# A change to a kernel

A Trainium2 kernel in Tile. Each change is traced through the code before it is run; then its result is given, and at the end why.

## The inputs

From the reference program:

~~~python
D_MODEL = 1024
BATCH = 1
SEQ = 256
DEPTH = 2
CTX_LEN = 256
GRID_W = 64
N_MIXERS = 2
D_FF = 4 * D_MODEL
S5_GROUP_CH = 16
S5_GROUPS = D_MODEL // S5_GROUP_CH
S5_STATE = 64
S5_DT_MIN = 1e-3
S5_DT_MAX = 1e-1
GDN_KEY_HEADS = 8
GDN_VALUE_HEADS = 16
GDN_HEAD_DIM = 128
GDN_QK_DIM = GDN_KEY_HEADS * GDN_HEAD_DIM
GDN_V_DIM = GDN_VALUE_HEADS * GDN_HEAD_DIM
GDN_CHUNK = 64
GDN_CONV = 5
GDN_IN_DIM = 2 * GDN_QK_DIM + 2 * GDN_V_DIM + 4 * GDN_VALUE_HEADS
N_S5_LAYERS = (DEPTH + 1) // 2
N_GDN_LAYERS = DEPTH // 2
NORM_EPS = 1e-6
kernel_name = 'hybrid_s5_gated_deltanet_dit'
~~~

The reference program's inputs, by name, type and shape:

~~~text
x: float32 [1, 256, 1024]
c: float32 [1, 1024]
ctx: float32 [1, 256, 1024]
c_ctx: float32 [1024]
ada_w: float32 [2, 1024, 6144]
ada_b: float32 [2, 6144]
norm1_w: float32 [2, 1024]
norm2_w: float32 [2, 1024]
mlp_w1: float32 [2, 1024, 4096]
mlp_w2: float32 [2, 4096, 1024]
s5_lam_re: float32 [1, 2, 64, 64]
s5_lam_im: float32 [1, 2, 64, 64]
s5_log_dt: float32 [1, 2, 64]
s5_b_re: float32 [1, 2, 64, 64, 16]
s5_b_im: float32 [1, 2, 64, 64, 16]
s5_c_re: float32 [1, 2, 64, 16, 64]
s5_c_im: float32 [1, 2, 64, 16, 64]
s5_d: float32 [1, 1024]
s5_w_glu: float32 [1, 1024, 2048]
gdn_w_in: float32 [1, 1024, 6208]
gdn_conv_w: float32 [1, 5, 4096]
gdn_a_log: float32 [1, 2, 16]
gdn_dt_bias: float32 [1, 2, 16]
gdn_onorm_w: float32 [1, 128]
gdn_w_out: float32 [1, 2048, 1024]
final_norm_w: float32 [1024]
~~~

## The kernel

This version passes the check below. Parts that the changes do not touch are left out, as marked.

~~~python
from contextlib import ExitStack
import numpy as np
import concourse.bass as bass
import concourse.tile as tile
from concourse import mybir
from concourse._compat import with_exitstack
F32 = mybir.dt.float32
F32R = mybir.dt.float32r
F16 = mybir.dt.float16
BF16 = mybir.dt.bfloat16
AF = mybir.ActivationFunctionType
OP = mybir.AluOpType
class Clock:
# ... lines 14 to 25 left out
        self.ticks, self.turn, self.first, self.fresh = {}, {}, {}, []
# ... lines 27 to 31 left out
    def region(self, ap):
        lo = ap.offset
        if len(ap.ap):
            row = ap.ap[0][0]
            lo = lo % row if row > 0 and str(ap.space) != "MemoryType.DRAM" else 0
        hi = a = lo
        for st, n in ap.ap[1:]:
# ... lines 39 to 41 left out
    def access(self, ap):
        T = ap.tensor
# ... lines 44 to 46 left out
        if T.name not in self.slot:
# ... lines 48 to 54 left out
    def ready(self, ap):
        t = self.access(ap)
        lo, hi = self.region(ap)
# ... lines 58 to 61 left out
    def later(self, ap, eng):
        t = 0.0
        lo, hi = self.region(ap) if eng != "tensor" else (0, 1 << 30)
        for L in (self.wr, self.rd):
# ... lines 66 to 69 left out
    def probe(self, eng, ready, cost=0.03):
        G = self.gaps.setdefault(eng, [])
# ... lines 72 to 76 left out
    def place(self, eng, ready, cost):
        G = self.gaps.setdefault(eng, [])
# ... lines 79 to 89 left out
    def done(self, ap, t, write, eng=None, start=0.0):
# ... lines 91 to 93 left out
        if write:
            lo, hi = self.region(ap)
# ... lines 96 to 104 left out
    def follow(self, start, ins):
        L, late = self.log, start - self.window
# ... lines 107 to 264 left out
        self.gen, self.prio, self.after, self.eng = gen, prio, [a for a in after if a], eng
        self.end, self.ready, self.gate = None, 0.0, None
        self.held = False
def drive(clock, tasks, grain=0.25, until=None):
    live = [t for t in tasks if t.end is None]
    while live and not (until and all(t.end is not None for t in until)):
# ... lines 271 to 321 left out
def host_layout(i):
# ... lines 323 to 333 left out
    def rows(v):
# ... lines 335 to 377 left out
class K:
    def __init__(self, ctx, tc, ins, outs):
        self.tc, self.nc, self.I, self.O = tc, Timed(tc), ins, outs
# ... lines 381 to 383 left out
        self.row = self.pool(ctx, "row", 2)
# ... lines 385 to 391 left out
    def pool(self, ctx, name, bufs, **kw):
        return ctx.enter_context(self.tc.tile_pool(name=name, bufs=bufs, **kw))
    def bank(self, name, tag="bank", **kw):
        return self.ps.tile([128, 512], F32, name=name, tag=tag, **kw)
    def pin(self, ins):
        return self.tc.keep_in_program_order(ins)
    def rpow(self, ss, n, scale):
        nc = self.nc
        m = self.row.tile([128, n], F32, name="ms")
        nc.vector.tensor_scalar(m, ss, scale, EPS, op0=OP.mult, op1=OP.add)
# ... lines 402 to 409 left out
        nc.scalar.activation(th, cc, AF.Tanh, scale=0.5)
# ... lines 411 to 452 left out
        row = pool.tile([128, 512], F32, name="arow", tag="adab", bufs=1)
# ... lines 454 to 466 left out
    def ada_steps(self, l, b, pool):
        ld, mm = self.ada_load(l, b), self.ada(l, b, pool)
# ... lines 469 to 477 left out
    def s5_powers(self, lam):
        nc = self.nc
        W = 64
# ... lines 481 to 488 left out
        def tt(a, b, op, o=None):
# ... lines 490 to 529 left out
        sn, cs, sh = t(), t(), t()
        nc.scalar.activation(sn, ang, AF.Sin)
        nc.scalar.activation(cs, carg, AF.Sin)
        nc.scalar.activation(sh, ang, AF.Sin, scale=0.5)
# ... lines 534 to 564 left out
        x1 = tt(tt(mr2, lr, OP.mult), tt(ai, li, OP.mult), OP.add)
        V.tensor_tensor(eb[:, 0, 0], x1, rd, op=OP.mult)
        x2 = tt(tt(ai, lr, OP.mult), tt(mr2, li, OP.mult), OP.subtract)
# ... lines 568 to 580 left out
    def expand(self, out, src, b, signs):
        nc = self.nc
        for comp in range(2):
            n = (0, 3, 1, 2)[signs[comp]]
            for g2 in range(2):
                o = out[:, comp].rearrange("p l d (h g) -> p l d h g", h=2)[:, :, :, g2]
                m = src[:, :, comp].rearrange("p l (d b g) -> p l d b g", d=2, b=8)[:, :, :, b]
                first, last = comp == 0 and g2 == 0, comp == 1 and g2 == 1
                nc.tensor.matmul(o, self.sel[:, g2, 64 * n:64 * n + 128], m, start=first, stop=last, skip_group_check=True)
    def s5_x(self):
        self.X = [p.tile([128, 2, 2, 32, 32], F32, name=f"X{s}") for s, p in enumerate((self.mid, self.long))]
# ... lines 592 to 619 left out
    def s5_w(self, b):
# ... lines 621 to 625 left out
        for d in range(2):
            yield from self.Wslots.take()
            tmp = self.bank("wtmp", "scan", bufs=1).rearrange("p (g t c) -> p g t c", g=8, t=4)
            W = self.W[b, d] = E.tile([128, 8, 8, 16], F32, name="W", bufs=NW)
            self.mul_bc(nc.vector, W, tmp, eb[:, :, :, d], bc[:, :, d], d == 0)
            nc.scalar.copy(W0[:, d, 0:8], W[:, :, 7 if d == 0 else 0])
# ... lines 632 to 634 left out
    def s5_in(self, b):
        nc = self.nc
        for d in range(2):
            Sin = []
            for q in range(2):
# ... lines 640 to 644 left out
                nc.scalar.copy(s.rearrange("p a b -> p (a b)"), tp)
# ... lines 646 to 653 left out
            for ri in range(2):
                for gi in range(4):
                    for g2 in range(2):
                        g8 = g2 * 4 + gi
                        nc.tensor.matmul(xv[64 * g2:64 * g2 + 64, ri, gi], Sin[g2][:, gi, ri * 64:ri * 64 + 64],
                                         self.U[:, 8 * b + g8], start=(ri == 0 and gi == 0), stop=(ri == 1 and gi == 3),
                                         skip_group_check=True)
            C, L = [x[:, :, d, :, 4 * b:4 * b + 4].rearrange("p r c g -> p r g c") for x in self.X]
            if d == 0:
                nc.scalar.copy(C[:, :, :, 1:32], xv[:, :, :, 0:31])
                nc.scalar.copy(L, xv[:, :, :, 31:63])
            else:
                nc.scalar.copy(C[:, :, :, 0:31], xv[:, :, :, 1:32])
                nc.scalar.copy(L[:, :, :, 0:31], xv[:, :, :, 33:64])
                nc.scalar.copy(L[:, :, :, 31:32], xv[:, :, :, 0:1])
# ... lines 669 to 674 left out
    def s5_v(self, b, Vv, eng, late):
        nc = self.nc
        dve = eng is nc.vector
# ... lines 678 to 685 left out
        nc.scalar.activation(C0, bc[:, 0], AF.Identity, scale=self.nsg)
# ... lines 687 to 695 left out
    def s5_k(self, p, late):
# ... lines 697 to 700 left out
        for e in range(2):
# ... lines 702 to 704 left out
            for gg in range(2):
                for n in range(5):
                    for q in range(4):
# ... lines 708 to 712 left out
                        nc.tensor.matmul(sp[32 * q:32 * q + 32, gg * 240 + c0 * 16:gg * 240 + c1 * 16], l, r,
                                         start=gg == 0 and n == 0, stop=gg == 1 and n == 4, skip_group_check=True)
            self.Cslots.give()
            nc.scalar.copy(strip[:, e], sp[:, 0:480])
# ... lines 717 to 728 left out
        for e in range(2):
            b = 2 * p + e
            yp = self.bank("yl")
            for s in range(2):
                for gg in range(2):
                    for q in range(4):
                        o = 256 * s + 128 * gg
                        nc.tensor.matmul(yp[32 * q:32 * q + 32, o:o + 128], self.U[:, 8 * b + 2 * q + gg, 32 * s:32 * s + 32],
                                         Kt[:, q, e, gg], start=s == 0 and gg == 0, stop=s == 1 and gg == 1, skip_group_check=True)
            nc.scalar.copy(self.yT[:, b], yp)
# ... lines 739 to 741 left out
    def s5_xn(self):
        nc = self.nc
        flat = [x.rearrange("p a b c d -> p (a b c d)") for x in self.X]
# ... lines 745 to 756 left out
        for s in range(2):
            for t in range(2):
                nc.scalar.activation(xn[:, :, s, t], xt[:, s, t].rearrange("p (g c) -> p g c", c=16), AF.Identity,
                                     scale=r[:, 2 * s + t:2 * s + t + 1])
# ... lines 761 to 764 left out
        nc.gpsimd.memset(self.X[0][:, :, 0, 0], 0.0)
        nc.gpsimd.memset(self.X[0][:, :, 1, 31], 0.0)
        yield
    def s5_u(self, pool):
# ... lines 769 to 781 left out
        nc.scalar.copy(md.rearrange("p a g s -> p a s g"), mp[:, 0:256].rearrange("p (a s g) -> p a s g", a=2, s=2))
# ... lines 783 to 790 left out
    def s5_scan(self, lo, hi):
        V = self.nc.vector
        for n in range(lo, hi):
            def at(n, swap=False):
                v = self.X[n // 32][:, :, :, 0]
                rs, ds, cs = v.ap[1][0], v.ap[2][0], 32
                n = n % 32
                return bass.AP(tensor=v.tensor, offset=v.offset + cs * n + (rs if swap else 0),
                               ap=[list(v.ap[0]), [-rs if swap else rs, 2], [ds + cs * (31 - 2 * n), 2], [1, 32]])
# ... lines 800 to 806 left out
    def s5_out(self, b, s):
        nc = self.nc
        Hs = self.late.tile([128, 2, 2, 4, 32], F32, name="Hs", bufs=NHS)
        for ri in range(2):
            for g2 in range(2):
                src = self.X[s][g2 * 64:g2 * 64 + 64, ri, :, :, 4 * b:4 * b + 4].rearrange("p d c g -> p d g c")
                (nc.vector.tensor_copy if (s and g2) else nc.scalar.copy)(Hs[ri * 64:ri * 64 + 64, :, g2], src)
# ... lines 814 to 817 left out
        cols = slice(256 * s, 256 * s + 256)
        if s == 0:
            nc.tensor.matmul(yp[:, 0:256], self.ident, self.yT[:, b, cols], start=True, stop=False, skip_group_check=True)
        for gg in range(2):
            for d in range(2):
                for q in range(4):
                    g8 = 2 * q + gg
                    nc.tensor.matmul(yp[32 * q:32 * q + 32, gg * 128:gg * 128 + 128], Hs[:, d, g8 // 4, g8 % 4], fl(Vv[:, d, g8]),
                                     start=s == 1 and gg == 0 and d == 0, stop=gg == 1 and d == 1, skip_group_check=True)
# ... lines 827 to 834 left out
        if s == 0:
            while self.scanned < min(63, 45 + 3 * b):
                yield HOLD
            self.pin(nc.vector.transpose(self.yT[:, b, cols], t))
# ... lines 839 to 862 left out
class Stream:
    def __init__(self, k, eng):
        self.k, self.eng, self.todo, self.out = k, eng, [], []
    def pull(self, n=1, pin=False):
        for src, shape in self.todo[:n]:
            self.out.append(self.k.wsplit(src, shape, self.eng, pin))
# ... lines 869 to 873 left out
class K2(K):
    def wsplit(self, src, shape, eng, pin=False):
# ... lines 876 to 879 left out
        lo = self.wr.tile([128, 1024], F32R, name="wlo", tag="wlo", bufs=self.nlo)
        ops = [nc.scalar.copy(hi, raw), eng.tensor_tensor(lo, raw, hi.bitcast(F32), op=OP.subtract)]
        if pin:
            for i in ops:
                self.pin(i)
        v = lambda t: t.rearrange("p (a b) -> p a b", a=shape[0])
        return v(hi), v(lo)
    def mm3(self, out, lh, ll, rh, rl, first, last, pin=False):
        for n, (l, r) in enumerate(((lh, rh), (lh, rl), (ll, rh))):
            i = self.nc.tensor.matmul(out, l, r, start=first and n == 0, stop=last and n == 2)
            if pin:
                self.pin(i)
    def gate_bcast(self, l, vec, streams, scale, gates, name, tag=None, pool=None, row=None, late=False):
        nc = self.nc
        b, h = divmod(vec, 2)
        row = row if row is not None else (pool or gates).tile([128, 512], F32, name=name + "r", **(dict(tag="Hs" if pool is self.late else "hf", bufs=2) if pool else {}))
        nc.sync.dma_start(row, self.arow[l, b])
        out = {}
        for s in streams:
            sel = (C_SELX, C_SELC)[s]
            g = out[s] = gates.tile([128, 1024], F32, name=f"{name}{s}", **(dict(tag=name) if pool else {}))
            for jj in range(2):
# ... lines 902 to 905 left out
                if late:
                    self.pin(i)
                    self.pin(nc.scalar.mul(o, ps, scale))
                else:
                    nc.vector.tensor_scalar(o, ps, scale, None, op0=OP.mult)
# ... lines 911 to 917 left out
    def split_out(self, h, hi, lo, eng):
        self.nc.scalar.copy(hi, h)
        eng.tensor_tensor(lo, h, hi.bitcast(F32), op=OP.subtract)
    def cols(self, h, dt, s):
        return h[:, :, dt] if s is None else h[:, s, dt]
# ... lines 923 to 932 left out
    def norm_cols(self, pool, tp, x, dg, mod, s, out, t, half, eng, acts=(1, 3)):
        nc = self.nc
        hf = pool.tile([128, 4, 128], F32, name="hf", bufs=2)
        for q in range(4):
            o, c = tp[:, q * 128:q * 128 + 128], slice((4 * half + q) * 128, (4 * half + q) * 128 + 128)
            if dg is None:
                nc.tensor.transpose(o, x[:, c], self.ident)
            else:
                nc.tensor.matmul(o, x[:, c], dg, start=q == 0, stop=q == 3, skip_group_check=True)
        for q in range(4):
            a, b = [m[:, s, 4 * half + q:4 * half + q + 1] for m in mod]
            if q in acts:
                nc.scalar.activation(hf[:, q], tp[:, q * 128:q * 128 + 128], AF.Identity, scale=a, bias=b)
# ... lines 946 to 956 left out
    def w_split(self, blocks):
        nc = self.nc
        for _, shape, *dst in blocks:
# ... lines 960 to 965 left out
            hi, lo = dst or [self.wr.tile([128, 1024], F32R, name=n, tag=n, bufs=self.nhi) for n in ("whi", "wlo")]
            nc.scalar.copy(hi, raw)
            n = 4 if self.loeng[0] is self.loeng[1] is nc.gpsimd else 2
            for j in range(n):
                h = slice(j * 1024 // n, (j + 1) * 1024 // n)
                self.loeng[2 * j // n].tensor_tensor(lo[:, h], raw[:, h], hi[:, h].bitcast(F32), op=OP.subtract)
            self.wslot.give()
            (self.wout if dst else self.wq).append([t.rearrange("p (a b) -> p a b", a=shape[0]) for t in (hi, lo)])
# ... lines 974 to 979 left out
    def y_split(self, s, b):
        nc = self.nc
        cols = slice(256 * s, 256 * s + 256)
        src = self.yT[:, b, cols].rearrange("p (t c) -> p t c", t=8)
        nat = lambda v: v[:, b, cols].rearrange("p (c t) -> p t c", t=8)
        nc.scalar.copy(nat(self.yh), src)
        nc.vector.tensor_tensor(nat(self.yl), src, nat(self.yh).bitcast(F32), op=OP.subtract)
        self.ysplit.add((s, b))
        yield
    def glu(self, s, pool):
# ... lines 990 to 992 left out
        for cg in range(4):
            ps = [self.bank("glu") for _ in range(2)]
            for blk in range(4):
# ... lines 996 to 998 left out
                for j in range(2):
                    dt = 2 * blk + j
                    for i in range(2):
                        sl = slice(256 * s + i * 128, 256 * s + i * 128 + 128)
# ... lines 1003 to 1007 left out
            for i in range(2):
                th = self.gl.tile([128, 256], F32, name="gth", bufs=2)
                nc.scalar.activation(th, ps[i][:, 256:512], AF.Tanh, scale=0.5)
                m = self.gl.tile([128, 256], F32, name="gm", bufs=2)
                nc.vector.scalar_tensor_tensor(m, th, 1.0, ps[i][:, 0:256], op0=OP.add, op1=OP.mult)
                cs = slice(cg * 256, cg * 256 + 256)
                x = self.xr[2 * s + i][:, cs]
                nc.gpsimd.tensor_tensor(m, m, g1[:, cs], op=OP.mult)
                nc.vector.tensor_tensor(x, x, m, op=OP.add)
    def mlp(self, pool, hh, hl, xr, gate, order, done):
# ... lines 1018 to 1021 left out
        def second(g, h1):
            h1h, h1l = h1
            ws = self.stream.get(4)
            for t in order:
                for dh in range(2):
                    ps = self.bank("w2")
                    for ft in range(4):
                        wh, wl = ws[ft]
                        sl = slice(t * 128, t * 128 + 128)
                        cs = slice(dh * 512, dh * 512 + 512)
                        self.mm3(ps, h1h[:, ft, sl], h1l[:, ft, sl], wh[:, 0, cs], wl[:, 0, cs], ft == 0, ft == 3, nt == 2 and g == 7)
                    a = pool.tile([128, 512], F32, name="ma", bufs=2)
                    nc.vector.tensor_tensor(a, ps, gate[t][:, cs], op=OP.mult)
                    (nc.gpsimd if g < 7 else nc.vector).tensor_tensor(xr[t][:, cs], xr[t][:, cs], a, op=OP.add)
# ... lines 1036 to 1039 left out
        for g in range(8):
# ... lines 1041 to 1044 left out
            def first(ft, s):
                if ft not in banks:
                    banks[ft] = self.bank("w1")
                fs = slice(ft * 128, ft * 128 + 128)
                o = banks[ft] if s is None else banks[ft][:, 256 * s:256 * s + 256]
# ... lines 1050 to 1052 left out
            if g == 0 and nt == 4:
                for ft in range(4):
                    first(ft, 0)
            for ft in range(4):
                first(ft, 0 if nt == 2 else 1 if g == 0 else None)
# ... lines 1058 to 1063 left out
                nc.vector.tensor_tensor(h1l[:, ft], sq, h1h[:, ft].bitcast(F32), op=OP.subtract)
                self.stream.pull(1, g == 0 and nt == 2)
                next(self.filler, 0)
            if prev is not None:
# ... lines 1068 to 1070 left out
    def half_squares(self, xt, room, ss, h):
        c = slice(512 * h, 512 * h + 512)
# ... lines 1073 to 1078 left out
    def final(self, pool, xl, t):
# ... lines 1080 to 1083 left out
        for h in range(2):
            c = slice(512 * h, 512 * h + 512)
# ... lines 1086 to 1089 left out
        for h in range(2):
            c = slice(512 * h, 512 * h + 512)
            if h == 0:
                nc.scalar.activation(y[:, c], z[:, c], AF.Identity, scale=r)
# ... lines 1094 to 1096 left out
def s5_phase(ctx, k):
    nc = k.nc
    with ExitStack() as cs:
        ck, ce = ExitStack(), ExitStack()
        k.ps = cs.enter_context(k.tc.tile_pool(name="ps5", bufs=4, space=bass.MemoryType.PSUM))
        k.mid = mid = k.pool(ck, "mid", 1, side="right")
        k.long = k.pool(cs, "long", 1)
# ... lines 1104 to 1110 left out
        def ecs(b):
# ... lines 1112 to 1120 left out
            nc.scalar.copy(k.ec[b].rearrange("p a b c d -> p (a b c d)"), p)
# ... lines 1122 to 1128 left out
        T = Task
# ... lines 1130 to 1159 left out
        more = [(0, 1), (0, 2)]
# ... lines 1161 to 1171 left out
        for b, after in ((0, []), (1, []), (2, []), (3, [0]), (4, [1]), (7, [2])):
# ... lines 1173 to 1185 left out
        k.late = k.pool(cs, "late", 1, reuse_waits="tile")
# ... lines 1187 to 1221 left out
M_INC, M_U, M_A, M_ID, M_OFF, M_G, NCONST2 = 0, 128, 256, 896, 960, 1024, 1026
NPR, NT, NQK, NCH, NHI, NRB, LZ = 1, 2, 4, 3, 2, 3, 2
NEARLY = 10
MS = (0, 1, 1, 0, 2, 3, 3, 2)
GDN0 = 803.4465179647354
def host_consts2():
    c = np.zeros((128, NCONST2), np.float32)
    p = np.arange(128) % 64
    J, I = p[:, None], np.arange(64)[None, :]
    for d in range(2):
        c[:, M_INC + 64 * d:M_INC + 64 * d + 64] = np.where((I >= J, I <= J)[d], 0.0, NEG)
# ... lines 1233 to 1239 left out
    c[:, M_ID:M_ID + 64] = I == J
# ... lines 1241 to 1249 left out
class K3(K2):
    def gdn_init(self, pool):
        nc, V, G = self.nc, self.nc.vector, self.nc.gpsimd
        P = self.g = pool
        c2 = self.c2 = P.tile([128, NCONST2], F32, name="c2")
        nc.sync.dma_start(c2, self.I["consts2"])
        self.cw = P.tile([128, 32, 5], F32, name="cw")
        nc.sync.dma_start(self.cw, self.I["conv"])
        self.onh = P.tile([128, 1], F32, name="on")
        nc.sync.dma_start(self.onh, self.I["onorm"])
        self.pp, self.npp = [], 0
        for n in range(2):
            t = P.tile([128, 524], F32, name=f"pp{n}")
            self.pin(G.memset(t, 0.0))
            self.pp.append(t)
        self.id16 = P.tile([128, 64], F16, name="id16")
        self.pin(G.tensor_copy(self.id16, c2[:, M_ID:M_ID + 64]))
        self.idm2 = P.tile([128, 128], F16, name="idm2")
        self.pin(G.tensor_scalar(self.idm2, self.ident, -2.0, None, op0=OP.mult))
        self.id1k = P.tile([128, 64], F32, name="id1k")
        self.pin(G.tensor_scalar(self.id1k, c2[:, M_ID:M_ID + 64], 1024.0, None, op0=OP.mult))
        V.tensor_scalar(self.cw, self.cw, 0.5, None, op0=OP.mult)
        V.tensor_scalar(self.onh, self.onh, 0.5, None, op0=OP.mult)
# ... lines 1273 to 1279 stand in the diff
        self.wslot, self.hslot, self.wq = Slots(4), Slots(NHI), []
        self.cslot, self.fslot = Slots(2), Slots(2)
        self.pslots, self.nproj = [Slots(NPR), Slots(1)], 0
# ... lines 1283 to 1289 stand in the diff
        return bass.AP(tensor=v.tensor, offset=v.offset, ap=[list(v.ap[0]), [2 * ms, 2], [-ms, 2], [1, n]])
    def gdn_gates(self, tmp, o):
        nc, V, G = self.nc, self.nc.vector, self.nc.gpsimd
        P, c2 = self.g, self.c2
        gc = tmp.tile([128, 2], F32, name="gc")
        nc.sync.dma_start(gc, self.I["gcol"])
        ps, slot = o.pop("ps"), o.pop("slot")
        room = iter(("ub0", "ub1", "ub0", "ub1", "ub0", "ub1", "N", "N"))
        def t():
            tag = next(room)
            return (self.gb.tile([128, 512], F32, name="gt", tag=tag) if tag == "N" else
                    self.gw.tile([128, 512], F32, name="gt", tag=tag, bufs=NRB))
# ... lines 1302 to 1306 left out
        nc.scalar.activation(e, a, AF.Exp, scale=-1.0)
# ... lines 1308 to 1322 left out
        self.pin(nc.scalar.activation(ea, gc[:, 1:2], AF.Exp))
# ... lines 1324 to 1326 left out
        V.tensor_tensor(co, gs, ea, op=OP.subtract)
# ... lines 1328 to 1332 left out
        for d in range(2):
            r = slice(64 + 32 * d, 96 + 32 * d)
            G.memset(m[r], 1.0)
            G.memset(m[r, (0 if d == 0 else 63):512:64], 0.0)
# ... lines 1337 to 1349 left out
        for k in range(8):
            for d in range(2):
                c = k if d == 0 else (3 - k if k < 4 else 11 - k)
                last = c * 64 + (63 if d == 0 else 0)
                o = k * 32 + d * 16
                nc.tensor.matmul(lp[:, o:o + 16], GR[64:128, last:last + 1].to_broadcast([64, 128]),
                                 self.ident[64:128, 64 + 32 * d:64 + 32 * d + 16], start=(k == 0 and d == 0), stop=(k == 7 and d == 1),
                                 skip_group_check=True)
# ... lines 1358 to 1361 left out
        self.gp = P.tile([128, 4, 2, 16], F32, name="gpn")
        V.tensor_tensor(self.gp, gt[:, :, 1, :, 0:16], gt[:, :, 0, :, 0:16], op=OP.subtract)
        self.egl = P.tile([128, 8, 2, 16], F32, name="egl")
# ... lines 1365 to 1367 left out
        self.egs = P.tile([128, 4, 2, 16], F32, name="egs")
        self.vsc = P.tile([128, 4, 2, 16], F32, name="vsc")
        pr = lambda x: x.rearrange("p (a b) h -> p a b h", a=2)
        glv = gl.rearrange("p (k e) d h -> p k e d h", e=2)
        for par in range(2):
            h = slice(64 * par, 64 * par + 64)
            for eo in range(2):
# ... lines 1375 to 1377 left out
                V.tensor_tensor(pr(self.vsc[h, :, eo]), pr(glv[h, :, eo, d]), src(self.gp), op=OP.subtract)
        nc.scalar.activation(self.egs, self.egs, AF.Exp)
        nc.scalar.activation(self.vsc, self.vsc, AF.Exp)
        self.egs = self.egs.rearrange("p a b h -> p (a b) h")
        self.neg = P.tile([128, 8, 16], F32, name="neg")
        G.tensor_scalar(self.neg, self.egs, -1.0, None, op0=OP.mult)
        self.vsc = self.vsc.rearrange("p a b h -> p (a b) h")
        yield
    def gdn_proj(self, streams, out):
# ... lines 1387 to 1392 left out
        ps = self.bank("proj", "pr", bufs=NPR) if slot is self.pslots[0] else self.cb[-self.pslots.index(slot)]
        for n, s in enumerate(streams):
            o = ps if s is None else ps[:, 256 * s:256 * s + 256] if len(streams) > 1 else ps[:, 0:256]
# ... lines 1396 to 1402 left out
    def conv_silu(self, st, ct, lat_only, out):
# ... lines 1404 to 1414 left out
        if not lat_only:
            nc.scalar.copy(pp[:, 2:258], ps[:, 0:256])
        nc.scalar.copy(latv(pp), seg(ps[:, 0:256] if lat_only else ps[:, 256:512]))
        slot.give()
        a, b = (260 if lat_only else 2), 522
        nc.scalar.activation(acc[:, a:b], pp[:, a:b], AF.Identity, scale=w(2))
# ... lines 1421 to 1436 left out
    def post_qk(self, p, q, st, ps):
        nc, V = self.nc, self.nc.vector
        W = self.gw
        nb, name = (4, 2)[q], "kq"[q]
# ... lines 1441 to 1447 left out
        for b in range(nb):
            nc.tensor.transpose(tp[:, b * 128:b * 128 + 128], fc[:, b * 128:b * 128 + 128], self.ident)
        kn = st[name + "n"] = W.tile([128, nb, 128], F32, name=name + "n", bufs=1 if q else NQK)
        nc.scalar.copy(kn.rearrange("p a b -> p (a b)"), tp[:, 0:nb * 128])
# ... lines 1452 to 1454 left out
        ss = W.tile([128, nb], F32, name=name + "ss")
        rs = W.tile([128, nb], F32, name=name + "rs")
        sq = W.tile([128, 128], F32, name="sq", bufs=1)
        for b in range(nb):
            nc.scalar.activation(sq, kn[:, b], AF.Square, accum_out=ss[:, b:b + 1])
        V.tensor_scalar(ss, ss, EPS, None, op0=OP.add)
        nc.gpsimd.tensor_tensor(rs, ss, self.mhalf[:, 0:nb], op=OP.pow)
# ... lines 1462 to 1464 left out
        for b in range(nb):
            nc.scalar.activation(kn[:, b], kn[:, b], AF.Identity, scale=rs[:, b:b + 1])
        yield
        tp = self.tr("kTp")
        for b in range(nb):
            nc.tensor.transpose(self.placed(tp[:, b // 2 * 256:b // 2 * 256 + 256], b % 2), kn[:, b], self.ident)
        kt = st[name + "t"] = W.tile([128, 2 * nb, 64], F32, name=name + "t", bufs=NQK)
        nc.scalar.copy(kt.rearrange("p a b -> p (a b)"), tp[:, 0:nb * 128])
        yield
    def prep_kk(self, p, st):
        nc, V = self.nc, self.nc.vector
        W = self.gw
        kt, qt = st["kt"], st["qt"]
        kk = self.tr("kk")
        for m in range(4):
            for par in range(2):
                c, h = 2 * m + par, slice(64 * par, 64 * par + 64)
                nc.tensor.matmul(kk[h, m * 64:m * 64 + 64], kt[:, c], kt[:, c], start=m == 0, stop=False, skip_group_check=True)
        for m in range(2, 4):
            for par in range(2):
                c, h = 2 * m + par, slice(64 * par, 64 * par + 64)
                nc.tensor.matmul(kk[h, 128 + m * 64:192 + m * 64], kt[:, c], qt[:, c - 4], start=False, stop=m == 3, skip_group_check=True)
        kks = st["kks"] = W.tile([128, 4, 64], F32, name="kks")
        V.tensor_tensor(kks, kk[:, 0:256].rearrange("p (a b) -> p a b", a=4), self.c2[:, M_OFF:M_OFF + 64].unsqueeze(1).to_broadcast([128, 4, 64]), op=OP.mult)
        kqs = st["kqs"] = W.tile([128, 2, 64], F32, name="kqs")
        nc.scalar.copy(kqs.rearrange("p a b -> p (a b)"), kk[:, 256:384])
        yield
    def post_v(self, p, h2, st, ps):
        nc, V = self.nc, self.nc.vector
        W = self.gw
# ... lines 1495 to 1497 left out
        vs = st["vs", h2] = W.tile([128, 4, 128], F32, name=f"vs{h2}", bufs=NRB)
# ... lines 1499 to 1501 left out
        nc.scalar.copy(vs, t.rearrange("p (a b) -> p a b", a=4))
        self.fslot.give()
        yield
    def post_z(self, p, h2, st, ps):
        nc, V = self.nc, self.nc.vector
        z, slot = ps.pop("ps"), ps.pop("slot")
        zs = st["zs", h2] = self.gw.tile([128, 256], F32, name=f"zs{h2}")
        th = self.gw.tile([128, 256], F32, name="zth", bufs=1)
        nc.scalar.activation(th, z[:, 0:256], AF.Tanh, scale=0.5)
        V.scalar_tensor_tensor(zs, th, 1.0, z[:, 0:256], op0=OP.add, op1=OP.mult)
        slot.give()
        yield
    def gdn_t(self, p, d, st):
        nc, V, G = self.nc, self.nc.vector, self.nc.gpsimd
        W, B, c2 = self.gw, self.gb, self.c2
        tb = lambda name: self.bank(name, f"t{d}", bufs=1)
        B8 = lambda x: x.rearrange("p (c i) -> p c i", i=64)
# ... lines 1519 to 1563 stand in the diff
            up = tb("up")
            quad(up, A, U)
            U = B.tile([128, 512], F16, name="U", tag=f"U{d}")
            nc.scalar.copy(U, up)
            yield
        tp = tb("tp")
        quad(tp, U, self.id16)
        T0 = B.tile([128, 512], F16, name="T0", tag=f"T{d}", bufs=1)
# ... lines 1572 to 1579 stand in the diff
        yield
        wp = tb("wp")
        quad(wp, E, U)
        U1 = B.tile([128, 512], F16, name="U1", tag=f"T{d}", bufs=1)
        V.scalar_tensor_tensor(U1, wp, 1.0 / 1024, U, op0=OP.mult, op1=OP.add)
        yield
        wp = tb("wp")
        quad(wp, E, U1)
        u = W.tile([128, 512], F32, name=f"ub{d}", bufs=NRB)
        V.scalar_tensor_tensor(u, wp, 1.0 / 1024, U, op0=OP.mult, op1=OP.add)
        st["ub", d] = B42(u)
        yield
    def gdn_chain(self, p, h2, st):
        nc, V = self.nc, self.nc.vector
        W = self.gw
        kt, qt, kn, vs = st["kt"], st["qt"], st["kn"], st["vs", h2]
        x = (2 * p + h2) % NCH
        ks, *kv = self.cp[x]
        vp = ks
        hd = 2 * p + h2
        col = lambda x, n: x[:, n, hd:hd + 1]
        new = lambda name, shape, bufs=1: W.tile(shape, F32, name=f"{name}{x}", bufs=bufs)
        mm = lambda o, l, r: nc.tensor.matmul(o, l, r, start=True, stop=True, skip_group_check=True)
        S = None
        for n in range(8):
            cs = (n, 3 - n if n < 4 else 11 - n)
            rows = [slice(64 * (c % 2), 64 * (c % 2) + 64) for c in cs]
            ms, lat = MS[n], n >= 4
            if S is None:
                r0 = vs[:, ms]
            else:
                for d in range(2):
                    mm(ks[rows[d]], kt[:, cs[d]], S[:, d])
                r0 = new("r0", [128, 128])
                V.scalar_tensor_tensor(r0, ks, col(self.neg, n), vs[:, ms], op0=OP.mult, op1=OP.add)
                if lat:
                    qs = self.tr("qs")[:, 0:128]
                    for d in range(2):
                        mm(qs[rows[d]], qt[:, cs[d] - 4], S[:, d])
                yield
            for d in range(2):
# ... lines 1621 to 1628 stand in the diff
            if lat:
                oa = oacc[:, ms - 2]
                if n < 6:
                    nc.scalar.activation(oa, qs, AF.Identity, scale=col(self.egs, n))
                else:
                    V.scalar_tensor_tensor(oa, qs, col(self.egs, n), oa, op0=OP.mult, op1=OP.add)
                vn = new("vn", [128, 128])
# ... lines 1636 to 1654 stand in the diff
                                               op0=OP.mult, op1=OP.add)
                S = Sn
                yield
            if lat:
                op = self.tr("op")[:, 0:128]
                for d in range(2):
                    mm(op[rows[d]], st["ibd", d][rows[d], cs[d] // 2 - 2, h2], vn[rows[d]])
                V.tensor_tensor(oa, oa, op, op=OP.add)
                yield
    def gdn_read(self, p, st, heads=(0, 1), keep=None):
        nc, V = self.nc, self.nc.vector
        W = self.gw
        n = len(heads)
        oss = W.tile([128, n, 2], F32, name="oss")
        on = W.tile([128, n, 2, 128], F32, name="onb", bufs=1)
# ... lines 1670 to 1675 left out
        for i, h2 in enumerate(heads):
            for m in range(2):
                nc.scalar.activation(on[:, i, m], st["o", h2][:, m], AF.Identity, scale=orr[:, 2 * i + m:2 * i + m + 1])
            self.oslot[(2 * p + h2) % NCH].give()
# ... lines 1680 to 1684 left out
        for i, h2 in enumerate(heads):
            yo = W.tile([128, 256], F32, name="yo", bufs=1)
            V.scalar_tensor_tensor(yo, t[:, 256 * i:256 * i + 256], self.onh, st["zs", h2], op0=OP.mult, op1=OP.mult)
            if keep is None:
# ... lines 1689 to 1693 left out
    def o_split(self, o, room=(("cacc", 2), ("cth", 2))):
        oh, ol = [self.gw.tile([128, 256], F32R, name=n, tag=t, bufs=b) for n, (t, b) in zip(("oh", "ol"), room)]
        self.nc.scalar.copy(oh, o)
        self.oeng.tensor_tensor(ol, o, oh.bitcast(F32), op=OP.subtract)
# ... lines 1698 to 1700 left out
    def gdn_out(self, h, keep):
# ... lines 1702 to 1712 left out
            o = self.gw.tile([128, 256], F32, name="of", tag="fc")
# ... lines 1714 to 1717 left out
        for t in range(2):
            sl = slice(t * 128, t * 128 + 128)
# ... lines 1720 to 1726 left out
    def gdn_result(self, pool, sc, h1):
        nc, V = self.nc, self.nc.vector
        row = lambda name, n: self.row.tile([128, n], F32, name=name, bufs=2)
        cols = lambda dh: slice(dh * 512, dh * 512 + 512)
        m = {}
        def gated(t, dh):
            x = m[t, dh] = pool.tile([128, 512], F32, name="wom", bufs=4)
            self.pin(V.tensor_tensor(x, self.wo[2 * t + dh], self.g3[:, cols(dh)], op=OP.mult))
        def added(t, dh):
            x = self.xl[t][:, cols(dh)]
            self.pin(V.tensor_tensor(x, x, m[t, dh], op=OP.add))
            self.half_squares(self.xl[t], xn[t], ss[t], dh)
        def root(t):
            nc.gpsimd.tensor_tensor(r[t], ms[t], self.mhalf[:, 0:1], op=OP.pow)
# ... lines 1741 to 1744 left out
        ss, ms, r = [row("ss2", 2) for _ in range(2)], [row("ms1", 1) for _ in range(2)], [row("rstd1", 1) for _ in range(2)]
        pin = lambda t, i: None if t else self.pin(i)
        mean = lambda t, dh: pin(t, self.half_mean(ss[t], ms[t], dh))
# ... lines 1748 to 1759 left out
        for half in range(2):
            for t in range(2):
                tp = self.bank("ntp", f"t{t}", bufs=1) if half else self.cb[t]
                self.norm_cols(pool, tp, self.xl[t], dg[t], (sc, self.mcol[1][:, 3]), 0, h1, t, half,
                               V, ((3,), (1, 3))[half])
                if half == t == 0:
                    mean(1, 0)
                    mean(1, 1)
                    root(1)
                    diag(1)
    def tail_init(self, hp, end):
        self.xl = [end.tile([128, 1024], F32, name=f"xl{t}") for t in range(2)]
        for t in range(2):
            self.nc.sync.dma_start(self.xl[t], self.xd[t])
        yield
# ... lines 1775 to 1784 stand in the diff
        st, blocks, pj, tasks, o = [dict() for _ in range(8)], [], [], [], {}
        ago = lambda L, n: L[-n] if len(L) >= n else []
        tt, ch, rd, zz, fl, qq = [], [], [], [], [], []
        keep, self.oeng = {}, self.nc.gpsimd
        def proj(src, cols, prio, out):
            blocks.append((src, (8, 128)))
            pj.append(T(self.gdn_proj(cols, out), prio, pj[-1:], "tensor"))
            tasks.append(pj[-1])
            return pj[-1]
        def queries(p):
            x = {}
            j = proj(I["w_in"][p], lat, 4, x)
            qq.append(T(self.post_qk(p, 1, st[p], x), 3, [j] + ago(ch, NQK), "scalar"))
            tasks.append(qq[-1])
        def gates(p):
            zz.append([])
            for h2 in range(2):
                x = {}
                j = proj(I["w_in"][8 + 2 * p + h2], lat, 4, x)
                zz[p].append(T(self.post_z(p, h2, st[p], x), 3, [j] + ago(rd, 2), "scalar"))
            tasks.extend(zz[p])
        def read(p):
            if p < 7:
                rd.append([T(self.gdn_read(p, st[p]), 2, ch[p] + zz[p], "gpsimd")])
            else:
                rd.append([T(self.gdn_read(p, st[p], (h2,), keep), 2, [ch[p][h2], zz[p][h2]] + rd[p - 1], "gpsimd") for h2 in range(2)])
            tasks.extend(rd[p])
        kq = []
        def keys(p):
            x = {}
            j = proj(I["w_in"][24 + p], full, 4, x)
            kq.append(T(self.post_qk(p, 0, st[p], x), 3, [j] + ago(ch, NQK), "scalar"))
            tasks.append(kq[-1])
        def gate():
            j = proj(I["w_gate"], (1, 0), 0, o)
            g.append(T(self.gdn_gates(tmp, o), 0, [j], "vector"))
            g.append(j)
        g = []
        for c in "qqg":
            {"q": lambda: queries(len(qq)), "k": lambda: keys(len(kq)), "g": gate}[c]()
        g, j = g
        def alone():
# ... lines 1827 to 1834 stand in the diff
                keys(p)
            k = kq[p]
            if len(qq) <= p:
                queries(p)
            kk = T(self.prep_kk(p, st[p]), 3, [k, qq[p]] + ago(tt, 2), "tensor")
            v = []
            for h2 in range(2):
# ... lines 1842 to 1848 stand in the diff
            tasks += [kk] + v + tt[p] + ch[p]
            if p >= LZ:
                if p > LZ:
                    gates(p - LZ)
                read(p - LZ)
        for p in range(8 - LZ, 8):
            gates(p)
            read(p)
        blocks += [(I["w_out"][h], (2, 512)) for h in range(16)]
        wo = [pj[-1]]
        for h in range(16):
            wo.append(T(self.gdn_out(h, keep), 5, wo[-1:] + (rd[7][h - 14:h - 13] if h > 13 else rd[h // 2]) + tt[7], "tensor"))
        tasks += wo[1:]
        self.wout = []
        tasks += [T(self.w_load(blocks), 0, [], "sync"), T(self.w_split(blocks), 3, [], "scalar")]
# ... lines 1864 to 1866 left out
        tasks = drive(self.clock, tasks, until=tt[7] + pj)
# ... lines 1868 to 1874 left out
        tasks.append(T(self.tail_init(hp, new("end")), 4, [], "sync"))
        self.clock.window = 1.0
        drive(self.clock, tasks)
# ... lines 1878 to 1882 left out
def tile_backbone(ctx, tc, *args):
# ... lines 1884 to 1886 left out
    I = ins
# ... lines 1888 to 1892 left out
    cp = ctx.enter_context(ExitStack())
    k.ps = cp.enter_context(k.tc.tile_pool(name="ps0", bufs=5, space=bass.MemoryType.PSUM, reuse_waits="tile"))
# ... lines 1895 to 1927 left out
    cp.close()
    cp = ctx.enter_context(ExitStack())
    k.ps = cp.enter_context(k.tc.tile_pool(name="ps1", bufs=1, space=bass.MemoryType.PSUM, reuse_waits="tile"))
# ... lines 1931 to 1940 left out
    with ExitStack() as c2:
# ... lines 1942 to 1945 left out
        cp.close()
# ... lines 1947 to 1973 left out
~~~

## The check

Each version is built for the chip and then run in the instruction-level simulator with its race detector on. The run must end, and the outputs must be finite and agree with the reference within bounds. A version can fail by a data race, a semaphore race, a deadlock, NaN or inf, wrong values, a read of memory that it has not written, or a refusal by the build. The simulator fills memory that was never written with NaN and refuses most reads of bytes that still belong to an earlier tile. Tile gives a tile its slot at its first write; tiles of one tag take their slots in the order in which the code first writes them, while other ready work may be reordered; a deadlock over slots is found when the kernel is built. The race detector takes semaphore waits and drains, with what follows from them, as order. Queue order serves between TensorE's matmuls and transposes, except in the row-tile case below; on another engine it does not order a compute instruction's write after an earlier compute instruction's read, whatever the distance. It also counts as data races, when nothing orders them, two engines on one PSUM bank and 32-partition quadrant, reads included; two matmuls from different row tiles of one tiling mode into one bank and quadrant; and two Pool instructions in which different Q7 cores both read or both write the same 16 partitions, the cores being counted from each operand's start partition. A wait on an engine's compute instruction covers its earlier compute instructions. Most reads of SBUF or PSUM bytes last written under another tensor's name are refused, padding included.

## Change 1, to the kernel above

~~~diff
--- before.py
+++ after.py
@@ -1273,7 +1273,7 @@
         self.nb, self.lo = [], []
         for n in range(2):
             for L, name in ((self.nb, "nb"), (self.lo, "lo")):
-                L.append(P.tile([128, 8, 128], F16, name=f"{name}{n}"))
+                L.append(P.tile([128, 512], F16, name=f"{name}{n}"))
         self.cb = [self.bank(f"c{n}", f"c{n}", bufs=1) for n in range(3)]
         self.cp = [(b[:, 0:128], b[:, 128:256], b[:, 256:384]) for b in self.cb] + [tuple(b[:, 384:512] for b in self.cb)]
         self.nhi, self.loeng = NHI, (G, V)
@@ -1283,7 +1283,7 @@
         self.oslot = [Slots(1) for _ in range(NCH)]
         self.v2 = []
         for x in range(NCH):
-            self.v2.append([P.tile([128, 2, 128], F32, name=f"v2{x}{n}") for n in range(2)])
+            self.v2.append([P.tile([128, 128], F32, name=f"v2{x}{n}") for n in range(2)])
     def swapped(self, x, h, d, n):
         v = x[h, 1, d]
         ms = x.ap[1][0]
@@ -1519,45 +1519,44 @@
         B42 = lambda x: x.rearrange("p (m h i) -> p m h i", m=4, h=2)
         mask = lambda n: c2[:, n:n + 64].unsqueeze(1).to_broadcast([128, 8, 64])
         halves = [slice(0, 64), slice(64, 128)]
+        quarters, two = [slice(0, 256), slice(256, 512)], [slice(0, 4), slice(4, 8)]
         X = B.tile([128, 512], F32, name="X")
         for h in halves:
             src = bass.AP(tensor=self.grd.tensor, offset=self.grd.offset + (8 * d + p) * 1024 + 2 * h.start,
                           ap=[[0, 64], [256, 4], [1, 128]])
             nc.sync.dma_start(X[h].rearrange("p (m e) -> p m e", m=4), src)
         yield
-        G.tensor_tensor(B8(X), B8(X), mask(M_INC + 64 * d), op=OP.add)
+        for b in two:
+            G.tensor_tensor(B8(X)[:, b], B8(X)[:, b], mask(M_INC + 64 * d)[:, b], op=OP.add)
         V.tensor_tensor(B42(X), B42(X), self.gp[:, :, d, 2 * p:2 * p + 2].unsqueeze(3).to_broadcast([128, 4, 2, 64]), op=OP.subtract)
         nc.scalar.activation(X, X, AF.Exp)
         yield
         N = B.tile([128, 512], F32, name="N")
         V.tensor_tensor(B42(N), B42(X), st["kks"].unsqueeze(2).to_broadcast([128, 4, 2, 64]), op=OP.mult)
-        G.tensor_tensor(B8(N), B8(N), mask(M_ID), op=OP.add)
+        for b in two:
+            G.tensor_tensor(B8(N)[:, b], B8(N)[:, b], mask(M_ID)[:, b], op=OP.add)
         yield
         ibd = st["ibd", d] = W.tile([128, 2, 2, 64], F32, name=f"ibd{d}", bufs=NRB)
         U = B.tile([128, 512], F16, name="U", tag=f"U{d}")
         V.tensor_tensor(B8(U), B8(N), mask(M_U + 64 * d), op=OP.mult)
         nb, lo = self.nb[d], self.lo[d]
-        for h in halves:
-            nc.scalar.copy(nb[h, :, h], B8(N)[h])
-        yield
-        for h in halves:
-            G.tensor_tensor(lo[h, :, h], B8(N)[h], nb[h, :, h], op=OP.subtract)
+        nc.scalar.copy(nb, N)
+        yield
+        for c in quarters:
+            G.tensor_tensor(lo[:, c], N[:, c], nb[:, c], op=OP.subtract)
         G.tensor_tensor(ibd, B42(X)[:, 2:4], st["kqs"].unsqueeze(2).to_broadcast([128, 2, 2, 64]), op=OP.mult)
-        def bd(out, l, r, first, last):
-            for b in range(8):
-                cs = slice(64 * b, 64 * b + 64)
-                nc.tensor.matmul(out[:, cs], l[:, b], r[:, cs], start=first and b == 0, stop=last and b == 7, skip_group_check=True)
-        def quad(out, l, r):
+        def quad(out, l, r, first=True, last=True):
             for b in range(8):
                 cs = slice(64 * b, 64 * b + 64)
                 for h in halves:
-                    nc.tensor.matmul(out[h, cs], l[h, cs], r[h, cs] if r is not self.id16 else r[h], start=b == 0, stop=b == 7, skip_group_check=True)
+                    nc.tensor.matmul(out[h, cs], l[h, cs], r[h, cs] if r is not self.id16 else r[h],
+                                     start=first and b == 0, stop=last and b == 7, skip_group_check=True)
         for n in range(5):
             T = B.tile([128, 512], F16, name="T", tag=f"T{d}", bufs=1)
             V.transpose(T, U)
             yield
             ap = tb("ap")
-            bd(ap, nb, T, True, True)
+            quad(ap, nb, T)
             A = B.tile([128, 512], F16, name="A", tag=f"A{d}", bufs=1)
             V.tensor_tensor(B8(A), B8(ap), mask(M_A + 64 * (5 * d + n)), op=OP.mult)
             yield
@@ -1572,8 +1571,8 @@
         nc.scalar.copy(T0, tp)
         yield
         ep = tb("ep")
-        bd(ep, nb, T0, True, False)
-        bd(ep, lo, T0, False, False)
+        quad(ep, nb, T0, True, False)
+        quad(ep, lo, T0, False, False)
         nc.tensor.matmul(ep, self.idm2, T0, start=False, stop=True, skip_group_check=True)
         E = B.tile([128, 512], F16, name="E", tag=f"A{d}", bufs=1)
         V.scalar_tensor_tensor(B8(E), B8(ep), 1024.0, self.id1k.unsqueeze(1).to_broadcast([128, 8, 64]), op0=OP.mult, op1=OP.add)
@@ -1621,8 +1620,7 @@
                 mm(vp[rows[d]], st["ub", d][rows[d], cs[d] // 2, h2], r0[rows[d]])
             if n < 7:
                 v2 = self.v2[x][n % 2]
-                for d in range(2):
-                    nc.scalar.activation(v2[rows[d], d], vp[rows[d]], AF.Identity, scale=self.vsc[rows[d], n, hd:hd + 1])
+                nc.scalar.activation(v2, vp, AF.Identity, scale=col(self.vsc, n))
             if n == 4:
                 yield from self.oslot[x].take()
                 oacc = st["o", h2] = new("oa", [128, 2, 128])
@@ -1636,19 +1634,11 @@
                 nc.scalar.copy(vn, vp)
             yield
             if n < 7:
-                if x < 3:
-                    kvw = self.cb[x][:, 128:384]
-                    mm(kvw, kn[:, ms], v2.rearrange("p d e -> p (d e)"))
-                else:
-                    for d in range(2):
-                        mm(kv[d], kn[:, ms], v2[:, d])
+                for d in range(2):
+                    mm(kv[d], kn[rows[d], ms], v2[rows[d]])
                 Sn = new("S", [128, 2, 128], 2)
                 if S is None:
-                    if x < 3:
-                        nc.scalar.copy(Sn.rearrange("p d e -> p (d e)"), kvw)
-                    else:
-                        for d in range(2):
-                            nc.scalar.copy(Sn[:, d], kv[d])
+                    nc.scalar.copy(Sn.rearrange("p d e -> p (d e)"), self.cb[x][:, 128:384])
                 else:
                     for d in range(2):
                         V.scalar_tensor_tensor(Sn[:, d], S[:, d], self.egl[:, n, d, hd:hd + 1], kv[d],
@@ -1775,10 +1765,6 @@
         self.g3 = self.gate_bcast(1, 2, (0,), 1.0, end, "g3", "t", row=self.pp[0][:, 0:512])[0]
         yield
         self.end = end
-    def gdn_zero(self):
-        for t in self.nb + self.lo + [t for v in self.v2 for t in v]:
-            self.pin(self.nc.gpsimd.memset(t, 0.0))
-            yield
     def gdn_phase(self, tmp, gb, hp, new):
         full, lat = (None,), (1,)
         I, T = self.I, Task
@@ -1827,8 +1813,7 @@
             self.loeng = (self.nc.gpsimd,) * 2
             yield
         tasks.append(T(alone(), 0, [j], "gpsimd"))
-        zero = T(self.gdn_zero(), 3, [j], "gpsimd")
-        tasks += [g, zero]
+        tasks.append(g)
         gates(0)
         for p in range(8):
             if len(kq) <= p:
@@ -1842,7 +1827,7 @@
                 x = {}
                 j = proj(I["w_in"][32 + 2 * p + h2], full, 4, x)
                 v.append(T(self.post_v(p, h2, st[p], x), 3, [j] + ago(ch, NRB), "scalar"))
-            tt.append([T(self.gdn_t(p, d, st[p]), 1, [g, zero, kk] + ago(tt, 1)[d:d + 1] + ago(ch, NRB), "gpsimd") for d in range(2)])
+            tt.append([T(self.gdn_t(p, d, st[p]), 1, [g, kk] + ago(tt, 1)[d:d + 1] + ago(ch, NRB), "gpsimd") for d in range(2)])
             for h2 in range(2):
                 fl.append(T(self.gdn_chain(p, h2, st[p]), 0, tt[p] + [v[h2]] + ([fl[-NCH]] if len(fl) >= NCH else []), "tensor"))
             ch.append(fl[-2:])
~~~

### Trace

1. The hunks in order.
- `gdn_init`: `nb`, `lo` go from [128, 8, 128] to [128, 512] F16; `v2` from [128, 2, 128] to [128, 128] F32. SBUF shrinks.
- `gdn_t`: adds `quarters`, `two`; the GpSimd adds on `X` and `N` are split by block; `nb` is one ScalarE copy, `lo` two GpSimd subtracts; `bd` is removed, `quad` gains `first`, `last`; `ap` (bank tag `t{d}`) uses `quad(ap, nb, T)`.
- `ep` uses `quad` for `nb` and `lo`, then the unchanged 128-row matmul with `idm2`.
- `gdn_chain`: one activation writes `v2` from `vp`.
- `kv[d]` comes from `mm(kv[d], kn[rows[d], ms], v2[rows[d]])`; the first `Sn` copies `self.cb[x][:, 128:384]`.
- `gdn_zero`, its task and its place in the `after` list of `gdn_t` are removed.

2. Is any byte read unwritten now that the memsets are gone? `nc.scalar.copy(nb, N)` writes all 128 × 512 of `nb` before `lo` or `quad` reads it. `lo[:, 0:256]` and `lo[:, 256:512]` cover `lo`. The activation writes all of `v2`. Its source `vp` is `ks`, [128, 128], written by `mm(vp[rows[d]], ...)` for both d. At n = 0, cs = (0, 3) gives rows 0:64 and 64:128; at n = 3, (3, 0); at n = 4, (4, 7); at n = 6, (6, 5). The parities always differ, so all 128 partitions are written. The removed block carried only scheduling edges on `zero`; data waits on `nb`, `lo`, `v2` come from Tile's access tracking.

3. Do the GpSimd splits put different Q7 cores on the same partitions? Every new Pool operand (`B8(X)[:, b]`, `B8(N)[:, b]`, `mask(...)[:, b]`, `lo[:, c]`, `N[:, c]`, `nb[:, c]`) starts at partition 0 and spans 128, so core k always has partitions 16k..16k+15. All are SBUF operands. Blocks 0:4 and 4:8 cover the 8 blocks, and `mask(..)[:, b]` is [128, 4, 64], the shape of `B8(X)[:, b]`.

4. Does `quad(ap, nb, T)` compute what `bd` did? Old `nb[:, b]` was block diagonal, with `B8(N)[h, b]` at rows h, columns h, so `out[h, cs] = N[h, cs].T @ T[h, cs]`. New: `l[h, cs]` is `nb[h, cs]`, the same 64 × 64 block. For b = 0, h = 0:64 reads partitions 0:64 and writes quadrants 0-1; h = 64:128 reads 64:128 and writes quadrants 2-3; b = 7 does the same at columns 448:512. Two row tiles write one bank, but in disjoint quadrants, so the detector's rule on one bank and quadrant is not met. `start` at b = 0 is set on both halves, each clearing the bits of its own quadrants only. The values match.

5. Is the accumulation into `ep` intact? `quad(ep, nb, T0, True, False)` clears both halves at b = 0 and sets the bits over all 512 columns; `quad(ep, lo, T0, False, False)` adds; the `idm2` matmul adds on all four quadrants. That last matmul is a 128 × 128 tile following 64 × 64 tiles into the same quadrants. The check's bank rule names row tiles "of one tiling mode", which these are not. Its ordering rule excepts row tiles generally, so a doubt remains here; the Trainium skill does not say how a change of tiling mode is ordered. This stays a possible fault.

6. The scale of the merged activation. Old: `self.vsc[rows[d], n, hd:hd + 1]` per half; new: `col(self.vsc, n)` is `vsc[:, n, hd:hd + 1]`, the union of the halves. Each partition gets the same scale as before.

7. The branch `x < 3`. `x = (2 * p + h2) % NCH` with NCH = 3 gives 0, 1, 2 only, so the fourth entry of `self.cp` is never used, and `self.cb[x][:, 128:384]` is always `kv[0]` followed by `kv[1]`. The copy into `Sn` reads the right columns.

8. The arithmetic of the new `kv[d]`. Old `v2[:, d]` was zero outside `rows[d]` of its parity buffer, so the 128-row contraction equalled `kn[rows[d], ms].T @ v2[rows[d]]`. For buffer n % 2 = 0, d = 0 has rows 0:64 at n = 0, 2, 4, 6, so the zeros stayed in place. The new form is equal in value.

9. Where do the two new matmuls write? From `self.cp`: `(b[:, 0:128], b[:, 128:256], b[:, 256:384])` of one bank `cb[x]`. Take p = 0, h2 = 0, x = 0, n = 0:
- d = 0: `kn[0:64, 0]` is 64 rows × 128 columns, `v2[0:64]` moving; output `cb[0][:, 128:256]`, partitions 0..127.
- d = 1: `kn[64:128, 0]`, `v2[64:128]`; output `cb[0][:, 256:384]`, partitions 0..127.
At n = 3 the rows swap (d = 0 has 64:128); at n = 6, the last trip with `n < 7`, d = 0 has 0:64 and d = 1 has 64:128. Both matmuls have tile size 64 × 128, one tiling mode, with row positions 0 and 64, since the Trainium skill (TensorE: Matmul & The Clock Gate) ties the row position to the operands' start partition. Both write all four quadrants of bank `cb[x]`.

10. Does anything order the pair? They are issued back to back in `for d in range(2)` with no `yield` between. Both wait on the same single activation that wrote `v2`; neither reads the other's output, and the columns are disjoint. Both outputs are slices of one PSUM tile, and Tile gives two TensorE instructions queue order only. The check states that queue order does not serve in the row-tile case, two row tiles of one tiling mode writing one bank and quadrant. The Trainium skill (PSUM — Partial Sum Buffer) says that different row tiles may not access one bank at the same time, that software must synchronise them, and that a different address in the same bank and quadrant still collides. A wait on another engine ahead of the d = 1 matmul, for an earlier reader of `kv[1]`, would cover only earlier work, not the d = 0 matmul. The pair is an unordered conflict on every trip n = 0..6 of every chain.

11. The neighbours for contrast. `mm(vp[rows[d]], ...)` also uses two row tiles, but writes `rows[d]`, disjoint quadrants. `mm(ks[rows[d]], kt[:, cs[d]], S[:, d])` contracts over all 128 rows. The old `kvw` was one 128-row matmul. Only the new `kv[d]` pair combines two row tiles with shared quadrants.

12. Bits and build. `mm` sets `start=True, stop=True` each time, so the second matmul clears bits and leaves the data of `kv[0]` readable; nothing accumulates there. Operands start at partitions 0 or 64, and the output starts at 0, all legal tile positions. No pool grows and no slot count changes, so neither space nor slot deadlock arises from the printed lines.

13. Weighing. Values, coverage of writes and Pool splits close. The `ep` mode change of step 5 is only possible, and would be of the same class. The `kv[0]`/`kv[1]` pair of steps 9 and 10 is certain on every schedule: two row tiles of one mode writing bank `cb[x]` on all quadrants without a wait. The forecast is a data race, a PSUM bank conflict, reported at the latest at n = 0 of the first `gdn_chain`.

Verdict before the run: it fails with a data race (chance of passing: 7 in 100).

### Result

The version failed with a data race.

~~~text
PsumBankConflict: PSUM bank conflict (core 0): PE WRITE(c0_6466) and the earlier PE WRITE(c0_6466) both use PSUM bank 0, partitions 0-31, and nothing orders them: the earlier instruction is PE instruction #4873 and engine PE is only synchronized with PE instructions through #4864. PSUM collision: two Tensor Engine matmuls from different row tiles (stationary operands at SBUF partitions 0 and 64, tiling mode 64x128) write the same PSUM bank quadrant (partitions 0-127 and 0-127) without ordering. The PE array runs different row tiles of one tiling mode concurrently; on trn2 this is NRT error 1004 (PSUM_COLLISION) at 4 or more fp32 columns per matmul and silently wrong sums at 1-2 columns.
Prior Instruction I-8140 :  PE Matmult wait:S[Activation_49]>=580 out=[dt.float32@c0_6466_set+128:[[512, 128], [1, 128]]] in=[dt.float32@v200_6469_set:[[128, 64], [1, 128]], dt.float32@kn_6946_set:[[512, 64], [1, 128]]] start_tensor_calc=True stop_tensor_calc=True tile_size=(64, 128) tile_position=(0, 0) 
Current Instruction I-8141 :  PE Matmult out=[dt.float32@c0_6466_set+256:[[512, 128], [1, 128]]] in=[dt.float32@v200_6469_set+8192:[[128, 64], [1, 128]], dt.float32@kn_6946_set+32768:[[512, 64], [1, 128]]] start_tensor_calc=True stop_tensor_calc=True tile_size=(64, 128) tile_position=(64, 0)  update:S[PE_49]+=6
~~~

## Trying a fix

Steps 9 and 10 found it: I-8140 and I-8141 are `mm(kv[d], ...)` for d = 0, 1, writing `c0_6466_set+128` and `+256` from tile positions (0, 0) and (64, 0). The second needs a wait reached through the first; reading `kv[0]` between them supplies it.

~~~diff
--- before.py
+++ after.py
@@ -1635,11 +1635,10 @@
             yield
             if n < 7:
+                Sn = new("S", [128, 2, 128], 2)
                 for d in range(2):
                     mm(kv[d], kn[rows[d], ms], v2[rows[d]])
-                Sn = new("S", [128, 2, 128], 2)
-                if S is None:
-                    nc.scalar.copy(Sn.rearrange("p d e -> p (d e)"), self.cb[x][:, 128:384])
-                else:
-                    for d in range(2):
+                    if S is None:
+                        nc.scalar.copy(Sn[:, d], kv[d])
+                    else:
                         V.scalar_tensor_tensor(Sn[:, d], S[:, d], self.egl[:, n, d, hd:hd + 1], kv[d],
                                                op0=OP.mult, op1=OP.add)
~~~

The reader of `kv[0]` waits for the d = 0 matmul. Tile serialises two engines on one bank of a tile, so the d = 1 matmul waits for that reader and hence for the first matmul. Values and tile counts stay. The `ep` chain of step 5 feeds `ub`, which precedes the reported pair, so it likely ran clean. The changed issue order leaves a small risk of another race or slot deadlock. Chance of passing: 87 in 100.

The patched version passed the check.

The run confirms that a reader of `kv[0]` between the two matmuls orders them; the patched version was not run on a chip. The patch cures the fault and keeps the smaller `v2` and the removed memsets. It gives up the single first copy into `Sn`. Separate banks for `kv[0]` and `kv[1]` could also serve, if PSUM has room for them.

## Why change 1 failed

The deciding rule is the one cited in step 10: two matmuls from different row tiles of one tiling mode may not write one bank and quadrant unsynchronised, even at different columns. The kernel before the change had the same bank layout, protected by one 128-row matmul into `kvw`.

The fault should show on a chip too: the message gives error 1004 on trn2 at 4 or more fp32 columns, and these write 128 (not run).

The trace in hindsight. Steps 9 and 10 decided it, and the message bears them out. The second suspect, step 5's 128-row `idm2` matmul into `ep` after the `quad` calls, is untouched by the repair, so the patched version has it. The checker therefore accepts that change of tiling mode; on the chip it is not run. Step 5 went too far on one point. The message limits the exception to row tiles of one tiling mode.

To carry over. When matmuls run from different row tiles of one tiling mode, as when a 128-row matmul is split on partition halves, list the bank and quadrants each one writes. Those that share a bank and quadrant need separate banks, separate quadrants, one row tile, a wait that covers the earlier one or an explicit drain between them, and disjoint columns do not help.
